# Gate tiles of the branch merges moved from per-merge temporaries into the prefetched weight ring, with a reordered merge schedule

A Trainium2 kernel in Tile, reviewed for correctness before it was run.

## The reference

~~~python
import jax, jax.numpy as jnp
from jax import lax
import numpy as np
D_MODEL = 1024
BATCH = 1
SEQ = 512
DEPTH = 2
MEM_LEN = 256
HEAD_DIM = 64
N_SB_HEADS = 8
N_FOX_HEADS = 8
N_MEM_HEADS = 4
MEM_HEAD_DIM = 128
SB_W = N_SB_HEADS * HEAD_DIM
FOX_W = N_FOX_HEADS * HEAD_DIM
MEM_W = N_MEM_HEADS * MEM_HEAD_DIM
N_BRANCH = 3
IN_W = 3 * SB_W + 3 * FOX_W + N_FOX_HEADS + MEM_W
D_FF = ((8 * D_MODEL // 3 + 127) // 128) * 128
Q_BLOCK = 128
RMS_EPS = 1e-6
kernel_name = 'hybrid_sb_fox_mem_macaron'
def _rmsnorm(t, g):
    t32 = t.astype(jnp.float32)
    t32 = t32 * lax.rsqrt(jnp.mean(t32 * t32, axis=-1, keepdims=True) + RMS_EPS)
    return t32.astype(t.dtype) * g
def _swiglu(t, w_gate, w_up, w_down):
    return (jax.nn.silu(t @ w_gate) * (t @ w_up)) @ w_down
def _split_heads(t, n_heads):
    b, s, _ = t.shape
    return t.reshape(b, s, n_heads, -1).transpose(0, 2, 1, 3)
def _merge_heads(t):
    b, h, s, d = t.shape
    return t.transpose(0, 2, 1, 3).reshape(b, s, h * d)
def _query_blocks(t):
    b, h, s = t.shape[:3]
    t = t.reshape((b, h, s // Q_BLOCK, Q_BLOCK) + t.shape[3:])
    return jnp.moveaxis(t, 2, 0)
def _unblock(o):
    nb, b, h, blk, d = o.shape
    return jnp.moveaxis(o, 0, 2).reshape(b, h, nb * blk, d)
def _stick_breaking_attention(q, k, v):
    b, h, s_len, d = q.shape
    scale = d ** -0.5
    key_pos = jnp.arange(s_len)
    def block(args):
        qb, i = args
        z = jnp.einsum('bhqd,bhkd->bhqk', qb, k).astype(jnp.float32) * scale
        q_pos = i * Q_BLOCK + jnp.arange(Q_BLOCK)
        mask = key_pos[None, :] < q_pos[:, None]
        log_beta = jax.nn.log_sigmoid(z)
        log_not = jnp.where(mask, log_beta - z, 0.0)
        log_between = lax.cumsum(log_not, axis=3, reverse=True) - log_not
        w = jnp.where(mask, jnp.exp(log_beta + log_between), 0.0)
        return jnp.einsum('bhqk,bhkd->bhqd', w.astype(v.dtype), v)
    out = lax.map(block, (_query_blocks(q), jnp.arange(s_len // Q_BLOCK)))
    return _unblock(out)
def _forgetting_attention(q, k, v, log_f):
    b, h, s_len, d = q.shape
    scale = d ** -0.5
    key_pos = jnp.arange(s_len)
    c = lax.cumsum(log_f.astype(jnp.float32), axis=2)
    neg = jnp.finfo(jnp.float32).min
    def block(args):
        qb, cb, i = args
        z = jnp.einsum('bhqd,bhkd->bhqk', qb, k).astype(jnp.float32) * scale
        z = z + cb[..., :, None] - c[..., None, :]
        q_pos = i * Q_BLOCK + jnp.arange(Q_BLOCK)
        mask = key_pos[None, :] <= q_pos[:, None]
        p = jax.nn.softmax(jnp.where(mask, z, neg), axis=-1)
        return jnp.einsum('bhqk,bhkd->bhqd', p.astype(v.dtype), v)
    out = lax.map(block, (_query_blocks(q), _query_blocks(c), jnp.arange(s_len // Q_BLOCK)))
    return _unblock(out)
def _memory_attention(q, k, v):
    z = jnp.einsum('bhqd,bhkd->bhqk', q, k).astype(jnp.float32) * (q.shape[-1] ** -0.5)
    p = jax.nn.softmax(z, axis=-1)
    return jnp.einsum('bhqk,bhkd->bhqd', p.astype(v.dtype), v)
def setup_inputs(seed: int = 0) -> dict:
    key = jax.random.key(seed)
    ks = jax.random.split(key, 32)
    L = DEPTH
    def w(k, shape, fan_in):
        return jax.random.normal(k, shape, jnp.float32) * (fan_in ** -0.5)
    def gain(k, shape):
        return 1.0 + 0.05 * jax.random.normal(k, shape, jnp.float32)
    return {
        'x': jax.random.normal(ks[0], (BATCH, SEQ, D_MODEL), jnp.float32),
        'mem': jax.random.normal(ks[1], (BATCH, MEM_LEN, D_MODEL), jnp.float32),
        'ffn1_pre_g': gain(ks[2], (L, D_MODEL)),
        'ffn1_post_g': gain(ks[3], (L, D_MODEL)),
        'ffn1_w_gate': w(ks[4], (L, D_MODEL, D_FF), D_MODEL),
        'ffn1_w_up': w(ks[5], (L, D_MODEL, D_FF), D_MODEL),
        'ffn1_w_down': w(ks[6], (L, D_FF, D_MODEL), D_FF),
        'mix_pre_g': gain(ks[7], (L, D_MODEL)),
        'mix_post_g': gain(ks[8], (L, D_MODEL)),
        'w_in': w(ks[9], (L, D_MODEL, IN_W), D_MODEL),
        'b_forget': 2.0 + 0.5 * jax.random.normal(ks[10], (L, N_FOX_HEADS), jnp.float32),
        'mem_norm_g': gain(ks[11], (D_MODEL,)),
        'w_mem_kv': w(ks[12], (L, D_MODEL, 2 * MEM_W), D_MODEL),
        'w_gate': w(ks[13], (L, D_MODEL, N_BRANCH * D_MODEL), D_MODEL),
        'b_gate': 0.02 * jax.random.normal(ks[14], (L, N_BRANCH * D_MODEL), jnp.float32),
        'w_br_sb': w(ks[15], (L, SB_W, D_MODEL), SB_W),
        'w_br_fox': w(ks[16], (L, FOX_W, D_MODEL), FOX_W),
        'w_br_mem': w(ks[17], (L, MEM_W, D_MODEL), MEM_W),
        'w_out': w(ks[18], (L, D_MODEL, D_MODEL), D_MODEL),
        'ffn2_pre_g': gain(ks[19], (L, D_MODEL)),
        'ffn2_post_g': gain(ks[20], (L, D_MODEL)),
        'ffn2_w_gate': w(ks[21], (L, D_MODEL, D_FF), D_MODEL),
        'ffn2_w_up': w(ks[22], (L, D_MODEL, D_FF), D_MODEL),
        'ffn2_w_down': w(ks[23], (L, D_FF, D_MODEL), D_FF),
    }
def reference(x, mem, ffn1_pre_g, ffn1_post_g, ffn1_w_gate, ffn1_w_up, ffn1_w_down,
              mix_pre_g, mix_post_g, w_in, b_forget, mem_norm_g, w_mem_kv, w_gate, b_gate,
              w_br_sb, w_br_fox, w_br_mem, w_out,
              ffn2_pre_g, ffn2_post_g, ffn2_w_gate, ffn2_w_up, ffn2_w_down):
    mem_n = _rmsnorm(mem, mem_norm_g)
    split_at = np.cumsum([SB_W, SB_W, SB_W, FOX_W, FOX_W, FOX_W, N_FOX_HEADS])
    h = x
    for l in range(DEPTH):
        f = _swiglu(_rmsnorm(h, ffn1_pre_g[l]), ffn1_w_gate[l], ffn1_w_up[l], ffn1_w_down[l])
        h = h + 0.5 * _rmsnorm(f, ffn1_post_g[l])
        u = _rmsnorm(h, mix_pre_g[l])
        proj = u @ w_in[l]
        q_sb, k_sb, v_sb, q_fx, k_fx, v_fx, f_logit, q_mem = jnp.split(proj, split_at, axis=-1)
        o_sb = _stick_breaking_attention(_split_heads(q_sb, N_SB_HEADS), _split_heads(k_sb, N_SB_HEADS),
                                         _split_heads(v_sb, N_SB_HEADS))
        log_f = jax.nn.log_sigmoid((f_logit + b_forget[l]).astype(jnp.float32)).transpose(0, 2, 1)
        o_fx = _forgetting_attention(_split_heads(q_fx, N_FOX_HEADS), _split_heads(k_fx, N_FOX_HEADS),
                                     _split_heads(v_fx, N_FOX_HEADS), log_f)
        k_mem, v_mem = jnp.split(mem_n @ w_mem_kv[l], 2, axis=-1)
        o_mem = _memory_attention(_split_heads(q_mem, N_MEM_HEADS), _split_heads(k_mem, N_MEM_HEADS),
                                  _split_heads(v_mem, N_MEM_HEADS))
        g_sb, g_fx, g_mem = jnp.split(jax.nn.sigmoid(u @ w_gate[l] + b_gate[l]), N_BRANCH, axis=-1)
        merged = (g_sb * (_merge_heads(o_sb) @ w_br_sb[l])
                  + g_fx * (_merge_heads(o_fx) @ w_br_fox[l])
                  + g_mem * (_merge_heads(o_mem) @ w_br_mem[l]))
        h = h + _rmsnorm(merged @ w_out[l], mix_post_g[l])
        f = _swiglu(_rmsnorm(h, ffn2_pre_g[l]), ffn2_w_gate[l], ffn2_w_up[l], ffn2_w_down[l])
        h = h + 0.5 * _rmsnorm(f, ffn2_post_g[l])
    return h
_drawn_inputs = setup_inputs
def setup_inputs(seed=0):
    import zlib
    import numpy as np
    out = dict(_drawn_inputs(seed))
    spreads = {}
    factors = {'mem_norm_g': 5.854, 'b_gate': 7.169}
    for name, (base, spread) in spreads.items():
        noise = np.random.default_rng([zlib.crc32(name.encode()), seed]).standard_normal(out[name].shape)
        drawn = base * np.exp(spread * noise) if base else spread * noise
        out[name] = __import__('jax').numpy.asarray(drawn.astype(out[name].dtype))
    for name, factor in factors.items():
        out[name] = (out[name] * factor).astype(out[name].dtype)
    return out
~~~

## The kernel before

This version passed the check below.

Parts that the change does not touch are left out, as marked.

~~~python
import itertools
from contextlib import ExitStack, contextmanager
import concourse.bass as bass
import concourse.tile as tile
from concourse import mybir
from concourse.masks import make_identity
from concourse._compat import with_exitstack
F32 = mybir.dt.float32
F32R = mybir.dt.float32r
BF16 = mybir.dt.bfloat16
AF = mybir.ActivationFunctionType
ALU = mybir.AluOpType
AX = mybir.AxisListType
PSUM = bass.MemoryType.PSUM
P = 128
EPS = 1e-6
@with_exitstack
def kernel_body(
    ctx: ExitStack,
    tc: tile.TileContext,
    x: bass.AP,
    mem: bass.AP,
# ... lines 23 to 45 left out
):
    nc = tc.nc
    _, S, D = x.shape
    M = mem.shape[1]
    L = w_in.shape[0]
    NT = S // P
    ND = D // P
    MT = M // P
    HD = 64
    NP = 4
    NH = 8
    HEAD_ROWS = ((slice(0, HD), slice(HD, P), 0), (slice(HD, P), slice(0, HD), 1))
    NMH = 4
    NF = 22
    FC = 8
    NC = 2
    TRI = (0, 512, 896, 1152)
    TRIW = 1280
    QLO = (0, 128, 256, 256)
    cst = ctx.enter_context(tc.tile_pool(name="cst", bufs=1))
    sb = ctx.enter_context(tc.tile_pool(name="sb", bufs=1))
    ps = ctx.enter_context(tc.tile_pool(name="ps", bufs=1, space=PSUM))
    nc.scalar.preload_act_table_set("natural_log_exp_and_others")
    ident = cst.tile([P, P], F32, name="ident")
    make_identity(nc, ident)
    ident16 = ident[:].bitcast(BF16)[:, 1::2]
    eps_t = cst.tile([P, 1], F32, name="eps_t")
    nc.vector.memset(eps_t[:], D * EPS)
    one_t = cst.tile([P, 1], F32, name="one_t")
    nc.vector.memset(one_t[:], 1.0)
    causal16 = cst.tile([P, P], BF16, name="causal16")
    ends16 = cst.tile([P, S], BF16, name="ends16")
    sel = cst.tile([104, NH], F32, name="sel")
    def tmp(name):
        return sb.tile([P, S], F32, tag="f32t", bufs=5, name=name)
    BUFS = {"u": 2, "v": 6, "q": 2, "k": 2, "o": 8, "tri": 2, "raw": 4, "rs": 2, "cs": 1, "wh": 4, "wl": 4, "f": 4}
    def stile(shape, tag, name, dt=F32R):
        return sb.tile(shape, dt, tag=tag, bufs=BUFS[tag], name=name)
    def blk(tag, name):
        return stile([P, 2, S], tag, name)
    def pbank(tag, name):
        return ps.tile([P, S], F32, tag=tag, bufs=4, name=name)
    gain_srcs = (ffn1_pre_g, ffn1_post_g, mix_pre_g, mix_post_g, ffn2_pre_g, ffn2_post_g)
    memg = cst.tile([P, ND], F32, name="memg")
    hbgate = cst.tile([P, L, 3 * ND], F32, name="hbgate")
    bfor = cst.tile([NH, L], F32, name="bfor")
    nbfor = cst.tile([NH, L], F32, name="nbfor")
    def vectors():
        vecs, n = tmp("vecs"), L * 3 * ND
        nc.gpsimd.dma_start(vecs[0:ND, 0:P], mem_norm_g.rearrange("(d p) -> d p", p=P))
        nc.gpsimd.dma_start(vecs[0:n, P:2 * P], b_gate.rearrange("l (d p) -> (l d) p", p=P))
        yield 0.0
        pt = pbank("z", "vecs_t")
        nc.tensor.transpose(pt[:, 0:ND], vecs[0:ND, 0:P], ident[0:ND, 0:ND])
        nc.tensor.transpose(pt[:, P:P + n], vecs[0:n, P:2 * P], ident[0:n, 0:n])
        nc.scalar.copy(memg[:], pt[:, 0:ND])
        bias = pt[:, P:P + n].rearrange("p (l d) -> p l d", l=L)
        nc.scalar.mul(hbgate[:], bias, 0.5)
        yield 0.2
    def gain_row(i, l, tag, name):
        t = stile([P, D], tag, name, F32)
        nc.sync.dma_start(t[:], gain_srcs[i][l:l + 1, :].broadcast_to([P, D]))
        return t
    def more_constants():
        later = tc.keep_in_program_order
        t0 = tmp("c0")
        later(nc.vector.memset(t0[:, :P], 0.0))
        nc.gpsimd.affine_select(out=t0[:, 256:256 + P], in_=t0[:, :P], pattern=[[-1, P]], compare_op=ALU.is_ge,
                                fill=-1e30, base=0, channel_multiplier=1)
        later(nc.vector.tensor_copy(causal16[:], t0[:, 256:256 + P]))
        t2, t3 = tmp("c2"), tmp("c3")
        later(nc.vector.memset(t2[:], 0.0))
        nc.gpsimd.affine_select(out=t3[:], in_=t2[:], pattern=[[-1, S]], compare_op=ALU.not_equal,
                                fill=1.0, base=S - P - 1, channel_multiplier=1)
        later(nc.vector.tensor_copy(ends16[:], t3[:]))
        t1 = tmp("c1")
        later(nc.vector.memset(t1[:104, :8], 0.0))
        for c in (0, 32, 64, 96):
            later(nc.vector.tensor_scalar(t1[c:c + 8, :8], ident[c:c + 8, c:c + 8], -1.0, None, ALU.mult))
        later(nc.vector.tensor_copy(sel[:], t1[:104, :8]))
        with nc.allow_non_contiguous_dma(reason="small vectors"):
            nc.gpsimd.dma_start(bfor[:], b_forget.rearrange("l h -> h l"))
        nc.gpsimd.tensor_scalar(nbfor[:], bfor[:], -1.0, None, ALU.mult)
    @contextmanager
    def in_order(*engines):
# ... lines 131 to 136 left out
        for e in engines:
            prev = next((i for i in reversed(traced[:at]) if i.engine == e.engine), None)
            for i in traced[at:]:
                if i.engine == e.engine:
                    if prev is not None:
                        tc.add_manual_dep(i, prev.name, nosync, reason="in_order")
                    prev = i
    HALVES = (slice(0, S // 2), slice(S // 2, S))
    FULL = slice(0, S)
    def split(h_ap, l_ap, src, scale=None, later=False):
# ... lines 147 to 149 left out
        else:
            both = [nc.scalar.activation(h_ap, src, AF.Copy, scale=scale)]
            make = lambda: nc.vector.scalar_tensor_tensor(l_ap, src, scale, h_ap.bitcast(F32), ALU.mult, ALU.subtract)
        if later:
            return make
        both.append(make())
        if Q.pinned:
            for ins in both:
# ... lines 158 to 175 left out
    PE_US = 1 / 2370.0
    class Unit:
        def __init__(self, src, k0, nk, c0, ncol, name, scale=None):
            self.tags, self.place = ("wh", "wl"), "raw"
            self.src, self.k0, self.nk, self.c0, self.ncol, self.name, self.scale = src, k0, nk, c0, ncol, name, scale
            self.h = self.raw = None
        def waits(self):
            return self.raw is None and self.h is None
        def ring(self):
            return self.place == "raw"
        def fetch(self):
            if not self.waits():
                return
            Q.fetched += self.ring()
            self.raw = stile([P, self.nk, self.ncol], self.place, "raw_" + self.name, F32)
            nc.sync.dma_start(self.raw[:], self.src[self.k0 * P:(self.k0 + self.nk) * P, self.c0:self.c0 + self.ncol]
                              .rearrange("(k p) c -> p k c", p=P))
        def load(self):
            if self.h is not None:
                return
            self.fetch()
            self.split_from(self.raw[:])
            self.loaded()
        def loaded(self):
            self.raw = None
            Q.fetched -= self.place == "raw"
            Q.fetch_ahead()
        def split_from(self, raw, **how):
            shape = [P, self.nk, self.ncol]
            if isinstance(self.tags, str):
                both = stile([P, 2] + shape[1:], self.tags, "w_" + self.name)
                self.h, self.l = both[:, 0], both[:, 1]
            else:
                self.h = stile(shape, self.tags[0], "wh_" + self.name)[:]
                self.l = stile(shape, self.tags[1], "wl_" + self.name)[:]
            return split(self.h, self.l, raw, scale=self.scale, **how)
    class BlockUnit(Unit):
        BLOCKS = {0: (0, 0), 3: (1, 1), 1: (1, 0), 6: (1, 0)}
        SUMS = {2: (0, (0, 1), (0, 0)), 5: (1, (1, 1), (0, 1))}
        def __init__(self, n, src, rows, k0, nk, ncol, keep, name, pair=None, behind=None, twin=None):
            super().__init__(src, k0, nk, 0, ncol, name)
            self.n, self.rows, self.keep, self.fetched = n, rows, keep, False
            self.pair, self.behind, self.twin = pair, behind, twin
            self.lent = False
            if twin is not None:
                twin.lent = True
        def waits(self):
            return not self.fetched and (self.behind is None or self.behind.h is not None)
        def ring(self):
            return self.n in self.BLOCKS and self.twin is None
        def block(self, dst, b, **how):
            r = (b[0] * self.rows + self.k0) * P
            src, c = (self.src, b[1] * self.ncol) if self.pair is None else (self.pair[b[1]], self.c0)
            issue = nc.gpsimd if how else nc.sync
            return issue.dma_start(dst, src[r:r + self.nk * P, c:c + self.ncol].rearrange("(k p) c -> p k c", p=P), **how)
        def fetch(self):
            if self.fetched:
                return
            self.fetched = True
            if self.n in self.SUMS:
                i, one, two = self.SUMS[self.n]
                t = self.keep.get(i, self.k0)
                tc.keep_in_program_order(self.block(t, one))
                tc.keep_in_program_order(self.block(t, two, accum_op=ALU.add))
            if self.ring():
                Q.fetched += 1
                self.raw = stile([P, self.nk, self.ncol], "raw", "raw_" + self.name, F32)
                self.block(self.raw[:], self.BLOCKS[self.n])
        def load(self):
            if self.h is not None:
                return
            self.fetch()
            if self.twin is not None:
                self.raw = self.twin.raw
            if self.n in self.SUMS:
                src = self.keep.get(self.SUMS[self.n][0], self.k0)
            elif self.n in (3, 6):
                src = self.keep.get(0, self.k0)
                nc.vector.tensor_tensor(src, src, self.raw[:], ALU.add)
            else:
                src = self.raw[:]
            self.split_from(src)
            if self.raw is not None and not self.lent:
                self.loaded()
            else:
                Q.fetch_ahead()
    class Keep:
        def __init__(self, make):
            self.make, self.got = make, {}
        def get(self, *key):
            if key not in self.got:
                self.got[key] = self.make(*key)
            return self.got[key]
    def block_units(order, keep, rows, nm, src, before, pair=None, c0=0):
        made = {}
        for n in order:
            for k in range(0, rows, 2):
# ... lines 273 to 277 left out
                made[n, k] = BlockUnit(n, src, rows, k, 2, S, keep, f"{nm}_{n}_{k}", pair, behind, twin)
                made[n, k].c0 = c0
        return made, [(n, [made[n, k] for k in range(0, rows, 2)]) for n in order]
    SUM = (0, 1, 2, 0, 2, 0, 0)
    TO = ((0, 0), (0, 0), (1, 1), (0, 1), (0, 1), (1, 1), (1, 0))
    def seeds(tag, name, parts):
        banks = [pbank(tag, f"{name}_{e}") for e in range(len(parts))]
        for pt, part in zip(banks, parts):
            nc.scalar.copy(pt[:], part)
        return banks
    def input_sums(st, src, name, ag):
        def whole(i, j):
            t = st["r", i, j] = stile([P, 4, S // 2], "f", f"r{name}_{i}{j}", F32)
            nc.vector.tensor_tensor(t[:], src.us[j][:, :, 0, HALVES[i]].bitcast(F32),
                                    src.us[j][:, :, 1, HALVES[i]].bitcast(F32), ALU.add)
        def block_sum(n, to, a, b, op):
            r = st["r", to // 10, to % 10][:]
# ... lines 295 to 313 left out
        yield
    def wpair(src, ktiles, c0, name, scale=None):
        return [Unit(src, k, min(4, ktiles - k), c0, 256, f"{name}_{k}", scale) for k in range(0, ktiles, 4)]
    class Queue:
        AHEAD = 4
        def __init__(self):
            self.jobs, self.at, self.gen, self.hold = [], 0, None, False
            self.chains, self.t = [], 0.0
            self.fetched = 0
            self.pinned = False
            self.since = 0.0
        def add(self, units, run, ready=None):
            self.jobs.append((units, run, ready))
            return len(self.jobs)
        def step(self, limit):
            while True:
                if self.gen is None:
                    if self.at >= limit:
                        return None
                    units, run, ready = self.jobs[self.at]
                    if ready is not None and not ready():
                        return None
                    for un in units:
                        un.load()
                    if not self.hold:
                        self.load_ahead()
                    self.gen = run()
                for us_ in self.gen:
                    self.since += us_
# ... lines 343 to 346 left out
        def load_ahead(self, n=AHEAD):
            ahead, i = 0, self.at + 1
            while i < len(self.jobs) and ahead < n:
                for un in self.jobs[i][0]:
                    un.load()
                    ahead += 1
                i += 1
            self.hold = False
        def load_next(self, n):
            for units, _, _ in self.jobs[self.at + 1:]:
                for un in units:
                    if un.h is None:
                        if n == 0:
                            return
                        un.load()
                        n -= 1
        def fetch_ahead(self):
            for units, _, _ in self.jobs[self.at:]:
                for un in units:
                    if un.waits():
                        if un.ring() and self.fetched == BUFS["raw"]:
                            return
                        un.fetch()
        def until(self, n):
            while self.at < n and self.step(n) is not None:
# ... lines 372 to 376 left out
        def spawn(self, chain, after=0.0):
            self.chains.append([self.t + after, chain])
        def weave(self, chain, limit, must=0):
            self.chains, self.t, self.limit = [], 0.0, limit
# ... lines 381 to 399 left out
    Q = Queue()
    hT = []
    hsave = nc.dram_tensor("hsave", (NT, P, D), F32, kind="Internal").ap()
    gsave = nc.dram_tensor("gsave", (3, 2, 2, P, D), F32, kind="Internal").ap()
    mn_saved = nc.dram_tensor("mn_saved", (2, P, ND, M), F32, kind="Internal").ap()
    HF = (slice(0, S), slice(S, D))
    FULL_D = slice(0, D)
# ... lines 407 to 409 left out
    RS = -16.0
# ... lines 411 to 425 left out
    class Sub:
        def __init__(self, name, g_post, g_pre, half, tag, slack=0.0):
            self.slack = slack
            self.name, self.g_post, self.g_pre, self.half, self.tag = name, g_post, g_pre, half, tag
# ... lines 430 to 434 left out
        def gains(self, quick=False):
# ... lines 436 to 449 left out
            self.sf, self.sh = ([sb.tile([P, 6], F32, tag="ns" + x, bufs=NT, name=f"n{x}{self.name}_{t}")
# ... lines 451 to 509 left out
    W_H, W_U = 4.8, (8.0, 7.0, 7.0, 5.7)
    W_N = (0.0, 0.0, 3.0, 2.0)
    TG = (0, 4, 8, 12, 16)
    EARLY = NF - 2
    HR = 8 * ("o",)
    ORDER = (0, 2, 3, 4, 5, 1, 6)
    FIRST = (0, 1, 2, 3, 4, 5, 6)
    def ffn(l, src, wg, wu, wd, dst, name, spare, aside=None):
# ... lines 518 to 658 left out
        def in_place(units):
# ... lines 660 to 662 left out
            Q.pinned = False
        def after_loading(units, run):
            def go():
                in_place(units)
# ... lines 667 to 748 left out
        DOWN = [(n, ci) for n in ORDER for ci in range(NC)]
# ... lines 750 to 835 left out
    def down(w, ktiles, act, emit, name, dst, marks, before=None, carry=False):
        PAIRS = ((0, 1), (2, 3))
        AFTER = {(0, 0): ((0, 1),), (0, 1): ((1, 1),), (1, 1): ((2, 1), (3, 1)), (2, 1): ((2, 0),), (2, 0): ((3, 0),)}
        banks = {}
        def seed(hf, ts):
            for t, b in AFTER.get((ts[0], hf), ()) if carry else ():
                parts = HALVES if halves(b, t) else (FULL,)
                banks[t, b] = [pbank("mm", f"p{name}_{b}_{t}_{i}") for i in range(len(parts))]
                for pt, c in zip(banks[t, b], parts):
                    nc.scalar.activation(pt[:, c], dst.fs[t][:, HF[b]][:, c], AF.Copy, scale=-1.0 if b else 1.0)
        def halves(hf, t):
            return t == NT - 1 and dst.g_pre is None and hf == 0
        def tiles(uns, hf, ts, done=None):
# ... lines 849 to 902 left out
    mem_rstd = cst.tile([P, MT, 2], F32, name="mem_rstd")
# ... lines 904 to 1058 left out
    def fox_head(q, k, value, j, qk, ot, name, ahead):
        rc = slice(0, 104 if j == 0 else P)
        ptile, stats = {}, sb.tile([P, NT, 2], F32, tag="st", bufs=2, name="st" + name)
# ... lines 1062 to 1087 left out
    def mem_head(q, ks, vs, hd, outs, name):
        scale = P ** -0.5
        pts = []
        for i2 in range(NT // 2):
# ... lines 1092 to 1098 left out
            st = sb.tile([P, 4], F32, tag="st4", bufs=4, name=f"st{name}_{i2}")
# ... lines 1100 to 1128 left out
        ot = blk("o", "o" + name)
        outs.append(ot)
        split(ot[:, 0], ot[:, 1], pv[:])
        yield ("pe", 1.3)
# ... lines 1133 to 1135 left out
    W_K = 4.0
    W_NEXT = 3.0
    SETS = (0, 1, 2)
    FOX = (2, 3, 0, 1)
    def forget_cumsum(l, fl, holder):
# ... lines 1141 to 1143 left out
        yield 0.3
        a, b = tmp(f"fa{l}")[:NH], tmp(f"fb{l}")[:NH]
        nc.scalar.activation(a, pt[:NH], AF.Abs, bias=bfor[:, l:l + 1])
        nc.scalar.activation(a, a, AF.Exp, scale=-1.0)
# ... lines 1148 to 1150 left out
        cs = stile([P, S], "cs", f"cs{l}")
        nc.gpsimd.memset(cs[:].bitcast(F32), 0.0)
        nc.scalar.copy(cs[0:NH], b)
        nc.vector.tensor_tensor(cs[32:32 + NH], b, cs[0:NH].bitcast(F32), ALU.subtract)
        for c in (0, 32):
            nc.gpsimd.tensor_copy(cs[64 + c:64 + c + NH], cs[c:c + NH])
        holder["cs"] = cs
    def mixing(l, src, ks, vs, values, dst):
        act = lambda k, c=FULL: quad_act(src.us)(k, c)
        st, marks = {}, {}
        def q_mem(c, un):
            for m in range(2):
# ... lines 1163 to 1166 left out
                split(qm[:, 0], qm[:, 1], pt[:])
                st.setdefault("qm", []).append(qm)
        def v_gates(br, c, un):
            st["fl"] = sb.tile([P, NT, NH], F32, tag="fl", bufs=1, name=f"fl{l}")
            for t in range(NT):
                if t % 2 == 0:
                    vt = stile([P, 4, 4, HD], "v", f"v{l}_{br}_{c}_{t // 2}")
                    st.setdefault(("v", br, c), []).append(vt)
                pt = pbank("mm", f"pv{l}_{br}_{c}_{t}")
                for un1 in un:
# ... lines 1177 to 1185 left out
        def v_half(br, c, un):
            for i in range(NT // 2):
                vt = stile([P, 4, 4, HD], "v", f"v{l}_{br}_{c}_{i}")
                st.setdefault(("v", br, c), []).append(vt)
                pt = pbank("mm", f"pv{l}_{br}_{c}_{i}")
                for e in range(2):
# ... lines 1192 to 1199 left out
        def v_all(br, un):
            for t in range(NT):
                vt = stile([P, 4, 4, HD], "v", f"v{l}_{br}_{t}")
                st.setdefault(("v", br), []).append(vt)
                pt = pbank("mm", f"pv{l}_{br}_{t}")
                for un1 in un:
                    yield from vproj(un1, act, t, pt)
                split(vt[:, :, 0:4:3, :], vt[:, :, 1:3, :], pt[:].rearrange("p (a e c) -> p a e c", a=4, e=2))
        def proj(key, un, scale):
# ... lines 1209 to 1215 left out
            else:
                twice = key[1] == 0
                t = st[key] = stile([P, 4 if twice else 3, S], "k", nm)
                for r, ro, j in HEAD_ROWS:
                    split(t[r, j], t[r, 2 + j if twice else 2], pt[r])
                    if twice:
                        nc.gpsimd.tensor_copy(t[ro, j::2], t[r, j::2])
                    else:
                        nc.gpsimd.tensor_copy(t[ro, j], t[r, j])
        def project_v(br, p):
            base = br * 1536 + 1024 + p // 2 * 2 * P
            if br == 0:
                un = [Unit(w_in[l], k, 2, base, S, f"v{l}_{br}_{k}") for k in range(0, ND, 2)]
                Q.add(un, lambda: v_all(br, un))
            elif (br, p) == (1, FOX[0]):
                un = [Unit(w_in[l], k, min(3, ND - k), base, 2 * P + NH, f"v{l}_{br}_{p}_{k}")
                      for k in range(0, ND, 3)]
                Q.add(un, lambda: v_gates(br, p // 2, un))
# ... lines 1234 to 1236 left out
        def project(br, p):
            base = br * 1536
            marks["before", br, p] = len(Q.jobs)
            for x, off, scale in (("q", 0, 0.125), ("k", 512, None)):
                un1 = Unit(w_in[l], 0, ND, base + off + p * P, P, f"{x}{l}_{br}_{p}")
                marks[br, p] = Q.add([un1], lambda x=x, un1=un1, scale=scale: proj((x, br, p), un1, scale))
        def factor(n):
# ... lines 1244 to 1247 left out
        def tokens(n, k):
            if n in (0, 1, 6):
                t, c = src.us[(0, 1, None, None, None, None, 1)[n]], HALVES[n // 6]
                return t[:, k, 0, c], t[:, k, 1, c]
            return tuple(t[:, k] for t in st["ag", n])
        def settle(br, i, j, banks=None):
            t = st.pop(("c", i, j))
            for m in range(4):
                c = HALVES[m % 2]
                d = br * ND + 4 * j + m
                nc.scalar.activation(t[:, m // 2, c], t[:, m // 2, c] if banks is None else banks[m // 2][:, c], AF.Tanh,
                                     bias=hbgate[:, l, d:d + 1], scale=-0.5 if j else 0.5)
            nc.scalar.dma_start(gsave[br, i, j], t[:].rearrange("p e q -> p (e q)"))
        def block_gates(br, n, uns, top):
            nm = f"g{l}_{br}"
# ... lines 1263 to 1273 left out
            for un in uns:
                for k in range(un.nk):
                    kk = un.k0 + k
                    for m in range(4):
                        c = slice(m * P, (m + 1) * P)
                        mm3(pts[m // 2][:, HALVES[m % 2]], un.h[:, k, c], un.l[:, k, c], *tokens(n, kk),
                            opens and kk == 0 and m % 2 == 0, ends and kk == ND // 2 - 1 and m % 2 == 1, free=True)
                        yield 3 * S // 2 * PE_US
            i, j = TO[n]
            if n == 0:
                t = st["p0", br] = stile([P, 2, S], "rs", f"c{nm}_00", F32)
                for e in range(2):
                    nc.scalar.copy(t[:, e], pts[e][:])
                if not early:
                    st["c", 0, 0] = t
                return
            if n in (2, 3, 6) or n == 1 and not seeded:
                st["c", i, j] = stile([P, 2, S], "f", f"c{nm}_{i}{j}", F32)
            t = st["c", i, j]
            if n == 1 and not seeded:
                for e in range(2):
                    nc.vector.tensor_tensor(t[:, e], st["p0", br][:, e], pts[e][:], ALU.add)
                return
            for e in range(2):
                if n in (2, 3):
                    nc.scalar.copy(t[:, e], pts[e][:])
                elif n in (4, 5):
                    nc.vector.tensor_tensor(t[:, e], t[:, e], pts[e][:], ALU.add)
            if n == 4 and top == 1:
                st["gb", 1] = seeds("mm", f"{nm}_1", [st["c", 0, 0][:, e] for e in range(2)])
            if n not in (2, 3):
                settle(br, i, j, None if n in (4, 5) else pts)
        def merge(br, w_br, dp, early=0, tag="mm"):
            ub = wpair(w_br[l], NP, dp * 256, f"wb{l}_{br}_{dp}", scale=0.5)
            order = FOX if br == 1 else None
            gate, banks = [], []
            def products(m, part):
                if len(banks) <= m:
                    banks.append(pbank(tag, f"pb{l}_{br}_{2 * dp + m}"))
                yield from gemm(banks[m][:], ub, m, list_act(st["o", br]), order, part)
            def begin():
                for m in range(2):
                    yield from products(m, slice(0, early))
            def run():
                if br == 2 and dp == 0:
                    st["merged"] = [stile([P, 2, S], "f", f"mg{l}_{i}", F32) for i in range(ND // 2)]
                    st["ms"] = []
                for m in range(2):
                    d = 2 * dp + m
                    gate.append(tmp(f"ga{l}_{br}_{d}"))
                    c = slice(d % 4 * S // 2, (d % 4 + 1) * S // 2)
                    nc.gpsimd.dma_start(gate[m][:].rearrange("p (i q) -> p i q", i=2),
                                        gsave[br, :, d // 4, :, c].rearrange("i p q -> p i q"))
                for m in range(2):
                    d = 2 * dp + m
                    a = gate[m]
                    yield from products(m, slice(early, NP))
                    md = st["merged"][d // 2][:, d % 2]
                    nc.vector.scalar_tensor_tensor(md if br == 2 else a[:], a[:], 1.0, banks[m][:], ALU.add, ALU.mult)
                    if br != 2:
                        nc.vector.tensor_tensor(md, md, a[:], ALU.add)
                    if br == 1:
                        mt = blk("v" if d < 4 else "qk"[d % 2], f"ms{l}_{d}")
                        split(mt[:, 0], mt[:, 1], md)
                        st["ms"].append(mt)
            if early:
                marks["begun", br] = min(marks.get(("begun", br), 1 << 20), Q.add(ub, begin))
                return lambda: Q.add([], run)
            return Q.add(ub, run)
        marks["values"] = values
        todo, made = [], None
        for br, order in zip(SETS, (FIRST, ORDER, ORDER)):
            keep = Keep(lambda i, k0, br=br: stile([P, 2, S], "v" if br == SETS[1] and i == 0 else "o", f"kt{l}_{br}_{i}_{k0}", F32)[:])
            made, rounds = block_units(order, keep, ND // 2, f"wg{l}_{br}", w_gate[l][:, br * D:(br + 1) * D], made)
            top = max((1, 4), key=order.index)
            todo.append([(uns, lambda br=br, n=n, uns=uns, top=top: block_gates(br, n, uns, top)) for n, uns in rounds])
        Q.add(*todo[0].pop(0), src.ready((0, 1)))
        Q.add(*todo[0].pop(0))
        Q.add(*todo[1].pop(0))
        summed = input_sums(st, src, f"m{l}", factor)
        def queries(c, un):
            next(summed)
            yield from q_mem(c, un)
        def park():
            for i in range(NT):
                nc.sync.dma_start(hsave[i], hT[i][:])
        for c in range(2):
            un = wpair(w_in[l], ND, 3080 + c * 256, f"qm{l}_{c}")
            marks["qm", c] = Q.add(un, lambda c=c, un=un: queries(c, un), src.ready(range(NT)) if c == 0 else None)
            if c == 0:
                Q.add([], lambda: iter(park() or ()))
                marks["first"] = len(Q.jobs)
        def tables(name):
            tc.keep_in_program_order(nc.scalar.preload_act_table_set(name))
        def closing():
            tables("exp_and_others")
            settle(SETS[0], 0, 0)
            next(summed)
            yield 0.0
        Q.add([], closing)
        for one in todo[0] + todo[1] + todo[2][:3]:
            marks["tri"] = Q.add(*one)
        for one in todo[2][3:]:
            Q.add(*one)
        heads = [(0, p) for p in range(NP)] + [(1, p) for p in FOX]
        project(*heads[0])
        project_v(*heads[0])
        marks["v"] = len(Q.jobs)
        for i, (br, _) in enumerate(heads):
            if i + 1 < len(heads):
                project(*heads[i + 1])
            if i in (2, 5):
                project_v(*heads[4 if i == 2 else 6])
                marks.setdefault("forget", len(Q.jobs))
            if br == 0:
                marks["mem"] = merge(2, w_br_mem, i)
            else:
                for dp in ((0,), (1,), (), (2, 3))[i - NP]:
                    marks.setdefault("sb", len(Q.jobs))
                    merge(0, w_br_sb, dp)
        marks["fox"] = len(Q.jobs)
        for rest in [merge(1, w_br_fox, dp, 3, tag) for dp, tag in enumerate(("mm", "z"))]:
            rest()
        for dp in range(2, ND // 2):
            merge(1, w_br_fox, dp)
        limits = [marks["before", *h] for h in heads[2:]] + [marks["fox"], marks["begun", 1]]
        limits = [min(n, marks["sb"]) if i < NP else n for i, n in enumerate(limits)]
        def reload():
            dst.begin()
            new_h(f"m{l}")
            for i in range(NT):
                nc.sync.dma_start(hT[i][:], hsave[i])
        down(w_out[l], ND, lambda k, c=FULL: list_act(st["ms"])(k, c), lambda t, hf, pt, last: pt, f"wo{l}", dst, marks, reload)
        def run():
            Q.until(marks["tri"])
            st["o", 2] = []
            def mems():
                def head(i):
                    Q.until(marks["qm", i // 2])
                    return mem_head(st["qm"][i], ks, vs, i, st["o", 2], f"m{l}_{i}")
                def part(g):
                    for kind, us_ in g:
                        yield (kind, us_)
                        if kind == "wait":
                            return
                gen = head(0)
                yield from part(gen)
                for i in range(NMH):
                    if i + 1 < NMH:
                        following = head(i + 1)
                        yield from ((k_, u_) for k_, u_ in part(following) if k_ == "pe")
# ... lines 1425 to 1445 left out
            def causal(n):
                if n % 2 == 0:
                    Q.past(marks[heads[n // 2]], W_K, Q.limit)
                if n == NH:
                    Q.until(marks["mem"])
                    st["o", 1] = [blk("o", f"o{l}_1_{p}") for p in range(NP)]
                steps = 1 if n in begun else 0
                for kind, us_ in begun.pop(n, None) or head_of(n):
# ... lines 1454 to 1465 left out
                if n % 2 == 1 and n + 1 < 2 * NH:
                    Q.limit = max(Q.limit, limits[n // 2 + 1])
            st["o", 0] = [blk("o", f"o{l}_0_{p}") for p in range(NP)]
            Q.weave(mems(), marks[0, 1])
            Q.weave(causal(0), limits[0])
            Q.until(marks["fox"])
        marks["run"] = run
        return marks
    LAYERS = range(L)
    kvs = [([], []) for _ in LAYERS]
    subs = [Sub("x", None, (0, 0), False, "k")]
    for l in LAYERS:
        subs.append(Sub(f"a{l}", (1, l), (2, l), True, "k", 6.0 if l == 0 else 7.5))
        subs.append(Sub(f"b{l}", (3, l), (4, l), False, "v"))
        subs.append(Sub(f"c{l}", (5, l), (0, l + 1) if l < L - 1 else None, True, "k"))
    def warm(n):
        for _ in range(n):
            tc.keep_in_program_order(nc.tensor.matmul(wps[:], wsb[:, 0:P], wsb[:, 0:S], start=True, stop=True))
    def begin():
        sub = subs[0]
        new_h("x")
        Q.hold = True
        nc.sync.dma_start(hT[0][:], x[0, 0:P, :])
        warm(6)
        sub.gains(quick=True)
        nc.sync.dma_start(hT[1][:], x[0, P:2 * P, :])
        ug = Q.jobs[0][0][:4]
        for un in ug[2:]:
            un.place = "v"
        for un in ug[:2]:
            un.fetch()
        nc.sync.dma_start(hT[2][:], x[0, 2 * P:3 * P, :])
        for un in ug[2:]:
            un.fetch()
        nc.sync.dma_start(hT[3][:], x[0, 3 * P:4 * P, :])
        sub.begin()
        sub.alloc()
# ... lines 1503 to 1514 left out
        def scaled(t, hf, r):
            nc.vector.scalar_tensor_tensor(sub.fs[t][:, HF[hf]], hT[t][:, HF[hf]], r, sub.spread[hf][:], ALU.mult, ALU.mult)
        with in_order(nc.scalar, nc.vector):
            r = stats(0)
            scaled(0, 0, r)
            r1 = stats(1)
            low0 = ug[0].split_from(ug[0].raw[:], later=True)
            turn(0, 0)
            warm(2)
# ... lines 1524 to 1526 left out
            scaled(1, 1, r1)
            low1 = ug[1].split_from(ug[1].raw[:], later=True)
            for t in range(2):
                turn(t, 1)
            lows[0, 0]()
            lows[1, 0]()
            low0()
            ug[0].loaded()
            lows[0, 1]()
            lows[1, 1]()
            low1()
            ug[1].loaded()
            r = stats(2)
            for hf in range(2):
                scaled(2, hf, r)
            for un in ug[2:]:
                un.load()
            for pt, c in zip(sub.spread, HF):
                nc.scalar.copy(sub.gq[:, c], pt[:])
# ... lines 1546 to 1552 left out
    def boundary(before, must, limit):
        Q.until(before["late"])
        Q.weave(None, limit, must)
    wps, wsb = pbank("z", "warm"), tmp("warm").bitcast(BF16)
    nc.vector.memset(wsb[:, 0:S], 0.0)
    mc = None
    for l in LAYERS:
# ... lines 1560 to 1571 left out
        boundary(ma, ma["end"], mb["first"])
        mb["run"]()
        mc = ffn(l, subs[i + 2], ffn2_w_gate, ffn2_w_up, ffn2_w_down, subs[i + 3], f"c{l}", "o")
        for part, units in zip(mb["next"], (mc["early"][:2], mc["early"][2:])):
# ... lines 1576 to 1578 left out
_INS = ['x', 'mem', 'ffn1_pre_g', 'ffn1_post_g', 'ffn1_w_gate', 'ffn1_w_up', 'ffn1_w_down',
# ... lines 1580 to 1582 left out
def kernel(**inputs):
# ... lines 1584 to 1588 left out
    for name in _INS:
        a = _np.ascontiguousarray(inputs[name])
        arrays[f"in_{name}_dram"] = a
        args.append(nc.dram_tensor(f"in_{name}_dram", a.shape, mybir.dt.from_np(a.dtype), kind="ExternalInput").ap())
    args.append(nc.dram_tensor("out_0_dram", (1, 512, 1024), F32, kind="ExternalOutput").ap())
# ... lines 1594 to 1598 left out
~~~

## The change

The saved sigmoid gates used to be read back inside each merge by a GpSimd DMA into two temporaries. The change makes each merge's gates a queue unit, `GateUnit`, so that one sync-queue DMA brings both feature tiles into a `raw` slot ahead of time, like a weight. The multiply then reads the raw tile directly, branch 2 writes straight into `merged`, and only branches 0 and 1 need a temporary. One stick-breaking merge is moved one head later, and the temporary pool gets a sixth buffer.

~~~diff
--- before.py
+++ after.py
@@ -76,9 +76,9 @@
     causal16 = cst.tile([P, P], BF16, name="causal16")
     ends16 = cst.tile([P, S], BF16, name="ends16")
     sel = cst.tile([104, NH], F32, name="sel")
     def tmp(name):
-        return sb.tile([P, S], F32, tag="f32t", bufs=5, name=name)
+        return sb.tile([P, S], F32, tag="f32t", bufs=6, name=name)
     BUFS = {"u": 2, "v": 6, "q": 2, "k": 2, "o": 8, "tri": 2, "raw": 4, "rs": 2, "cs": 1, "wh": 4, "wl": 4, "f": 4}
     def stile(shape, tag, name, dt=F32R):
         return sb.tile(shape, dt, tag=tag, bufs=BUFS[tag], name=name)
     def blk(tag, name):
@@ -208,8 +208,22 @@
             else:
                 self.h = stile(shape, self.tags[0], "wh_" + self.name)[:]
                 self.l = stile(shape, self.tags[1], "wl_" + self.name)[:]
             return split(self.h, self.l, raw, scale=self.scale, **how)
+    class GateUnit(Unit):
+        def __init__(self, br, dp, name):
+            super().__init__(gsave[br, :, dp // 2], 0, 2, dp % 2 * S, S, name)
+        def fetch(self):
+            if not self.waits():
+                return
+            Q.fetched += 1
+            self.raw = stile([P, 2, S], "raw", "ga_" + self.name, F32)
+            nc.sync.dma_start(self.raw[:], self.src[:, :, self.c0:self.c0 + S].rearrange("i p x -> p i x"))
+        def load(self):
+            self.fetch()
+            self.h = self.raw
+        def gate(self, m):
+            return self.h[:, :, HALVES[m]]
     class BlockUnit(Unit):
         BLOCKS = {0: (0, 0), 3: (1, 1), 1: (1, 0), 6: (1, 0)}
         SUMS = {2: (0, (0, 1), (0, 0)), 5: (1, (1, 1), (0, 1))}
         def __init__(self, n, src, rows, k0, nk, ncol, keep, name, pair=None, behind=None, twin=None):
@@ -1305,9 +1319,9 @@
                 settle(br, i, j, None if n in (4, 5) else pts)
         def merge(br, w_br, dp, early=0, tag="mm"):
             ub = wpair(w_br[l], NP, dp * 256, f"wb{l}_{br}_{dp}", scale=0.5)
             order = FOX if br == 1 else None
-            gate, banks = [], []
+            banks, gates = [], GateUnit(br, dp, f"{l}_{br}_{dp}")
             def products(m, part):
                 if len(banks) <= m:
                     banks.append(pbank(tag, f"pb{l}_{br}_{2 * dp + m}"))
                 yield from gemm(banks[m][:], ub, m, list_act(st["o", br]), order, part)
@@ -1319,28 +1333,25 @@
                     st["merged"] = [stile([P, 2, S], "f", f"mg{l}_{i}", F32) for i in range(ND // 2)]
                     st["ms"] = []
                 for m in range(2):
                     d = 2 * dp + m
-                    gate.append(tmp(f"ga{l}_{br}_{d}"))
-                    c = slice(d % 4 * S // 2, (d % 4 + 1) * S // 2)
-                    nc.gpsimd.dma_start(gate[m][:].rearrange("p (i q) -> p i q", i=2),
-                                        gsave[br, :, d // 4, :, c].rearrange("i p q -> p i q"))
-                for m in range(2):
-                    d = 2 * dp + m
-                    a = gate[m]
                     yield from products(m, slice(early, NP))
                     md = st["merged"][d // 2][:, d % 2]
-                    nc.vector.scalar_tensor_tensor(md if br == 2 else a[:], a[:], 1.0, banks[m][:], ALU.add, ALU.mult)
+                    a = md if br == 2 else tmp(f"ga{l}_{br}_{d}")[:]
+                    halves = lambda t: t.rearrange("p (i q) -> p i q", i=2)
+                    nc.vector.scalar_tensor_tensor(halves(a), gates.gate(m), 1.0, halves(banks[m][:]), ALU.add, ALU.mult)
+                    if m == 1:
+                        gates.loaded()
                     if br != 2:
-                        nc.vector.tensor_tensor(md, md, a[:], ALU.add)
+                        nc.vector.tensor_tensor(md, md, a, ALU.add)
                     if br == 1:
                         mt = blk("v" if d < 4 else "qk"[d % 2], f"ms{l}_{d}")
                         split(mt[:, 0], mt[:, 1], md)
                         st["ms"].append(mt)
             if early:
                 marks["begun", br] = min(marks.get(("begun", br), 1 << 20), Q.add(ub, begin))
-                return lambda: Q.add([], run)
-            return Q.add(ub, run)
+                return lambda: Q.add([gates], run)
+            return Q.add(ub + [gates], run)
         marks["values"] = values
         todo, made = [], None
         for br, order in zip(SETS, (FIRST, ORDER, ORDER)):
             keep = Keep(lambda i, k0, br=br: stile([P, 2, S], "v" if br == SETS[1] and i == 0 else "o", f"kt{l}_{br}_{i}_{k0}", F32)[:])
@@ -1387,9 +1398,9 @@
                 marks.setdefault("forget", len(Q.jobs))
             if br == 0:
                 marks["mem"] = merge(2, w_br_mem, i)
             else:
-                for dp in ((0,), (1,), (), (2, 3))[i - NP]:
+                for dp in ((0,), (), (1,), (2, 3))[i - NP]:
                     marks.setdefault("sb", len(Q.jobs))
                     merge(0, w_br_sb, dp)
         marks["fox"] = len(Q.jobs)
         for rest in [merge(1, w_br_fox, dp, 3, tag) for dp, tag in enumerate(("mm", "z"))]:
~~~

## The check

The check is the build for the chip, then a run in the instruction-level simulator with its race detector on. The run must end, and the outputs must be finite and agree with the reference within bounds. The ways it can end:

A. it passes
B. a data race: two accesses to the same memory (SBUF, PSUM or DRAM) that nothing orders, a PSUM bank conflict among them
C. a semaphore race: a wait that different increments can meet, or an increment or clear that is not ordered with a wait and can change what the wait sees
D. deadlock or hang: instructions wait on each other for ever, whether the build finds the cycle, the simulator stops, or the run times out
E. NaN or inf turns up in an output or on the way
F. wrong values: finite, but they differ from the reference by more than the check allows
G. a read of memory that was never written or still holds another tile's data, or an access out of bounds
H. the build refuses the kernel: no space, an operand or instruction that the hardware rules do not allow, or a check of the builder such as low-precision accumulation
I. the chip stops the program with an error

## The review, before the run

**Least trusted place: when `GateUnit.fetch` is traced relative to `settle`.**

The old read of `gsave` sat inside `run`, after every gate job had been traced. The new read is traced whenever `fetch_ahead` reaches the unit. `GateUnit` inherits `waits()`, which tests only `raw is None and h is None`. Nothing asks whether the gates exist yet. Tile orders accesses by trace order, so a read traced before its write becomes a write-after-read dependency and fetches old bytes.

The writer is `nc.scalar.dma_start(gsave[br, i, j], ...)` in `settle`. Branch 2 is last in `SETS` and uses `ORDER = (0, 2, 3, 4, 5, 1, 6)`. Its final round is n = 6, and `TO[6] = (1, 0)`, so `gsave[2, 1, 0]` is written at the end of that job. `GateUnit(2, 0)` reads `gsave[2, :, 0]`, which includes that block.

The units queued after round 6 are q0, k0, four V units, q1, k1, `ub` of `merge(2, 0)`, and its `gates`. The lookahead then runs as follows:

- At round 5, `load_ahead` covers rounds 1 and 6. The ring then holds q0, k0, v0, v2.
- At round 1, it counts the two units of round 6 and then loads q0 and k0. The ring now holds v0, v2, v4, v6.
- At round 6, it counts q0 and k0. Two is below `AHEAD = 4`, so it enters the V job and loads all four units, because the limit is tested only between jobs.
- Each V `loaded()` frees one ring place and calls `fetch_ahead`. The four places go to q1, k1, `ub` and **gates(2, 0)**.

All of this happens before `self.gen = run()` for round 6. The gate DMA is therefore traced before the only write of `gsave[2, 1, 0]`. If round 6 fetched its own block instead of sharing round 1's, the count would come out the same.

In layer 0 that internal DRAM block has never been written, so it reads as NaN. The multiply `(gate + 1) * banks[m]` puts NaN into `md` for tokens 256–511 of the first features. `w_out` and the norms spread it over those rows. In layer 1 the same read would return layer 0's gates.

**Checked and found sound**
- Indexing: column `dp % 2 * S + m * 256` of block `dp // 2` matches the old `d % 4 * S // 2` and `d // 4`. The `i p x -> p i x` view agrees with the bank's `p (i q)`.
- Operands: the multiply has one PSUM input, and all operands start at partition 0.
- Branches 0 and 1: all their `settle` calls are traced before branch 2's last rounds, so their prefetches read real data.
- Ring count near the end: the four fox gates can be live together, but each `ub` is split before the fourth gate is fetched. `Q.fetched` stays at 4.
- `gates.loaded()` follows the last reader at `m == 1`. It drops the reference, and Tile holds the slot until that reader is done.
- Race: Tile orders the gate read and the later write, so the wrong order gives wrong bytes and not an unordered pair.

**Remaining doubts**
- Deadlock: the round-6 gate write now waits on a read whose raw slot needs v6 split, and that split needs a `wh` slot freed by the k0 projection. A pinned ACT table load nearby could close a cycle, but PE should reach k0 without it.
- Space: the sixth `f32t` buffer costs 2 KiB per partition. A gate tile is 4 KiB, which fits the existing raw slot.
- Label: the cause is a read of unwritten DRAM. Since the simulator fills such memory with NaN, the likely symptom is a non-finite value, although a report of the read itself is possible.

Chances: A 6%, B 2%, C 1%, D 9%, E 45%, F 5%, G 26%, H 5%, I 1%.

Forecast: E

## The result

The version produced NaN or inf.

~~~text
NonfiniteError: gsave has 65536 nan elements, 50%
~~~

## The repair

A later version passed the same check. Against the failing version:

~~~diff
--- before.py
+++ after.py
@@ -204,20 +204,23 @@
             shape = [P, self.nk, self.ncol]
             if isinstance(self.tags, str):
                 both = stile([P, 2] + shape[1:], self.tags, "w_" + self.name)
                 self.h, self.l = both[:, 0], both[:, 1]
             else:
                 self.h = stile(shape, self.tags[0], "wh_" + self.name)[:]
                 self.l = stile(shape, self.tags[1], "wl_" + self.name)[:]
             return split(self.h, self.l, raw, scale=self.scale, **how)
     class GateUnit(Unit):
-        def __init__(self, br, dp, name):
+        def __init__(self, br, dp, name, ready):
             super().__init__(gsave[br, :, dp // 2], 0, 2, dp % 2 * S, S, name)
+            self.ready = ready
+        def waits(self):
+            return self.raw is None and self.h is None and self.ready()
         def fetch(self):
             if not self.waits():
                 return
             Q.fetched += 1
             self.raw = stile([P, 2, S], "raw", "ga_" + self.name, F32)
             nc.sync.dma_start(self.raw[:], self.src[:, :, self.c0:self.c0 + S].rearrange("i p x -> p i x"))
         def load(self):
             self.fetch()
             self.h = self.raw
@@ -1165,19 +1168,19 @@
         cs = stile([P, S], "cs", f"cs{l}")
         nc.gpsimd.memset(cs[:].bitcast(F32), 0.0)
         nc.scalar.copy(cs[0:NH], b)
         nc.vector.tensor_tensor(cs[32:32 + NH], b, cs[0:NH].bitcast(F32), ALU.subtract)
         for c in (0, 32):
             nc.gpsimd.tensor_copy(cs[64 + c:64 + c + NH], cs[c:c + NH])
         holder["cs"] = cs
     def mixing(l, src, ks, vs, values, dst):
         act = lambda k, c=FULL: quad_act(src.us)(k, c)
-        st, marks = {}, {}
+        st, marks, settled = {}, {}, []
         def q_mem(c, un):
             for m in range(2):
                 i = 2 * c + m
                 pt = pbank("mm", f"pqm{l}_{i}")
                 yield from gemm(pt[:], un, m, act)
                 qm = blk("qk"[m], f"qm{l}_{i}")
                 split(qm[:, 0], qm[:, 1], pt[:])
                 st.setdefault("qm", []).append(qm)
         def v_gates(br, c, un):
@@ -1266,18 +1269,19 @@
             return tuple(t[:, k] for t in st["ag", n])
         def settle(br, i, j, banks=None):
             t = st.pop(("c", i, j))
             for m in range(4):
                 c = HALVES[m % 2]
                 d = br * ND + 4 * j + m
                 nc.scalar.activation(t[:, m // 2, c], t[:, m // 2, c] if banks is None else banks[m // 2][:, c], AF.Tanh,
                                      bias=hbgate[:, l, d:d + 1], scale=-0.5 if j else 0.5)
             nc.scalar.dma_start(gsave[br, i, j], t[:].rearrange("p e q -> p (e q)"))
+            settled.append(br)
         def block_gates(br, n, uns, top):
             nm = f"g{l}_{br}"
             early = br in SETS[:2]
             if n == 2 and early:
                 p0 = st.pop(("p0", br))
                 st["gb", 0] = seeds("mm", f"{nm}_0", [p0[:, e] for e in range(2)])
                 if top == 1:
                     st["c", 0, 0] = p0
             seeded = n == 1 and top == 1
@@ -1314,19 +1318,19 @@
                 elif n in (4, 5):
                     nc.vector.tensor_tensor(t[:, e], t[:, e], pts[e][:], ALU.add)
             if n == 4 and top == 1:
                 st["gb", 1] = seeds("mm", f"{nm}_1", [st["c", 0, 0][:, e] for e in range(2)])
             if n not in (2, 3):
                 settle(br, i, j, None if n in (4, 5) else pts)
         def merge(br, w_br, dp, early=0, tag="mm"):
             ub = wpair(w_br[l], NP, dp * 256, f"wb{l}_{br}_{dp}", scale=0.5)
             order = FOX if br == 1 else None
-            banks, gates = [], GateUnit(br, dp, f"{l}_{br}_{dp}")
+            banks, gates = [], GateUnit(br, dp, f"{l}_{br}_{dp}", lambda: settled.count(br) == 4)
             def products(m, part):
                 if len(banks) <= m:
                     banks.append(pbank(tag, f"pb{l}_{br}_{2 * dp + m}"))
                 yield from gemm(banks[m][:], ub, m, list_act(st["o", br]), order, part)
             def begin():
                 for m in range(2):
                     yield from products(m, slice(0, early))
             def run():
                 if br == 2 and dp == 0:
~~~

## Which parts matter

Each of these was run through the same check:

- only the part of the repair at lines 1174 to 1174 (from `st, marks = {}, {}`) of the failing version: produced NaN or inf, as before

## Why

**The fault.** The change moved the read of the saved gates from inside `run` to `GateUnit.fetch`. The read is now traced when the queue's lookahead reaches the unit. `GateUnit` inherits `waits()`, which tests only `self.raw is None and self.h is None`. That test suits a weight, which is in DRAM from the start. The gates are written by the kernel itself, in `settle`: `nc.scalar.dma_start(gsave[br, i, j], ...)`. Tile takes dependencies from the order of the code, so a read traced first is not ordered behind the write; the write waits for the read.

**Order of events.** Branch 2 comes last in `SETS` and runs `ORDER = (0, 2, 3, 4, 5, 1, 6)`. Its four blocks are settled in rounds 4, 5, 1 and 6. `TO[1]` is (0, 0) and `TO[6]` is (1, 0), so `gsave[2, 1, 0]` is written last, at the end of round 6. `GateUnit(2, 0)` reads `gsave[2, :, 0]`, columns 0 to 511, from both blocks.

Before round 6 starts `self.gen = run()`, `load_ahead` counts q0 and k0 and then loads the whole four-unit V job. Each `loaded()` frees one of the four ring places and calls `fetch_ahead`. The next four units in the queue are q1, k1, the one unit of `ub`, and the gates of `merge(2, 0)`. The gate DMA is therefore traced before round 6 settles.

**The message.** The read covers 2 × 128 × 512 = 131072 elements. One of its two blocks contributes 128 × 512 = 65536, which is the "65536 nan elements, 50%". So one block had been written and the other had not. That fits a read after round 1 and before round 6, in layer 0, when `gsave[2, 1, 0]` had never been written. The percentage is of the read, since the whole of `gsave` holds 1572864 elements.

**The repair.** Three pieces act together:
- `settled.append(br)` in `settle` records each gate write after it is traced.
- The lambda `settled.count(br) == 4` tells when a branch is complete.
- `waits()` now also requires `self.ready()`.

Until the fourth write is traced, both `fetch_ahead` and `fetch` pass over the unit. A `load` that comes too early leaves `raw` and `h` as None, so the unit can still be fetched once `ready()` holds. By the time the merge job itself loads the gates, every block has been written in code order, and Tile makes the read wait. The count is right for each branch. Branch 0 does not settle in its round 1, but `closing` calls `settle(SETS[0], 0, 0)`, which makes four.

This is a cure, because it moves the read behind its writer. The run of the list's creation alone, `st, marks, settled = {}, {}, []`, failed as before: nothing appends to that list or consults it. The other pieces were not run apart.

The sixth `f32t` buffer, the `halves` views and the new merge order had nothing to do with it. The repair leaves them in place and the version passes.

**Not settled.** The message prints no block index and no layer. Parts of `step` and `block_units` are left out above, so the exact call that issued the fetch is traced from the visible lines, not observed.

## On a chip

The fault would do harm on a chip: the gate DMA would fetch whatever that DRAM block held before, which by the code is layer 0's gates when layer 1 runs, and the outputs would be wrong with no error raised by the code. This rests on the code's trace order and on the Trainium skill's "DMA: Bandwidth & Descriptors" page, by which a read gets an earlier DMA's data for certain only if it waits on that DMA's completion. What layer 0 would find there is not shown.

## The review in hindsight

The review named the cause and chose the right letter. The deciding step was to ask what `waits()` tests once the read leaves `run`: "Nothing asks whether the gates exist yet." It then counted the ring and placed **gates(2, 0)** ahead of round 6's `settle`, with `gsave[2, 1, 0]` as the block still missing. The message's 50% of a two-block read agrees with that.

The one difference concerns where the NaN was first reported; the run does not contradict the path the review traced. The review followed it into `md` and onwards through `w_out`, while the tool named `gsave`, the source of the DMA. The review did allow that "a report of the read itself is possible", but it gave 26% to G on that account, and the tool classed the event as non-finite.

## What to carry to other kernels

When a load is put into a prefetch queue built for inputs, check who writes its source. If the kernel writes it, check that the queue cannot issue the load until every write of the bytes it reads has been traced, because Tile orders accesses as the code issues them. Walk the lookahead with its real limits: a limit tested only between jobs, as in `load_ahead`, can reach further than its number suggests. In a NaN message, compare the count with the size of the read; here exactly half pointed to one unwritten block of two.
